# A change to a kernel

A Trainium2 kernel in Tile for eight cores. Each change is traced through the code before it is run; then its result is given, and at the end why.

## The inputs

From the reference program:

~~~python
D_MODEL = 1024
BATCH = 1
SEQ = 1024
DEPTH = 1
RET_HEADS = 4
RET_HD = 64
GDN_HEADS = 4
GDN_HD = 128
HG_HEADS = 4
HG_HD = 64
RET_W = RET_HEADS * RET_HD
GDN_W = GDN_HEADS * GDN_HD
HG_W = HG_HEADS * HG_HD
MIX_W = RET_W + GDN_W + HG_W
CHUNK = 64
CONV_W = 4
ROPE_BASE = 10000.0
N_GROUPS = 4
EXP_PER_GROUP = 8
N_EXPERTS = N_GROUPS * EXP_PER_GROUP
TOP_K = 2
D_EXPERT = 512
MOE_BLOCK = 256
EPS = 1e-6
_SPLITS = (RET_W,) * 4 + (GDN_W,) * 3 + (GDN_HEADS, GDN_HEADS, GDN_W) + (HG_W,) * 4
IN_W = sum(_SPLITS)
_SPLIT_IDX = tuple(int(v) for v in np.cumsum(_SPLITS)[:-1])
kernel_name = 'hybrid_ret_gdn_hgrn2_hmoe'
_drawn_inputs = setup_float32
def setup_float32(seed: int = 0) -> dict:
    key = jax.random.key(0)
    ks = jax.random.split(key, 20)
    f32 = jnp.float32
    def nrm(k, shape, scale):
        return jax.random.normal(k, shape, f32) * scale
    return {
        'x': nrm(ks[0], (BATCH, SEQ, D_MODEL), 1.0),
        'w_in': nrm(ks[1], (DEPTH, D_MODEL, IN_W), D_MODEL ** -0.5),
        'w_out': nrm(ks[2], (DEPTH, MIX_W, D_MODEL), MIX_W ** -0.5),
        'gdn_conv': nrm(ks[3], (DEPTH, CONV_W, 3 * GDN_W), CONV_W ** -0.5),
        'gdn_a_log': jnp.log(jax.random.uniform(ks[4], (DEPTH, GDN_HEADS), f32, 1.0, 16.0)),
        'gdn_dt_bias': nrm(ks[5], (DEPTH, GDN_HEADS), 0.5) - 2.0,
        'ret_norm': 1.0 + nrm(ks[6], (DEPTH, RET_W), 0.02),
        'gdn_norm': 1.0 + nrm(ks[7], (DEPTH, GDN_HD), 0.02),
        'hgrn_norm': 1.0 + nrm(ks[8], (DEPTH, HG_W), 0.02),
        'hgrn_lower_bounds': nrm(ks[9], (DEPTH, HG_W), 0.5),
        'attn_norm': 1.0 + nrm(ks[10], (DEPTH, D_MODEL), 0.02),
        'ffn_norm': 1.0 + nrm(ks[11], (DEPTH, D_MODEL), 0.02),
        'router_group': nrm(ks[12], (DEPTH, D_MODEL, N_GROUPS), D_MODEL ** -0.5),
        'router_expert': nrm(ks[13], (DEPTH, D_MODEL, N_EXPERTS), D_MODEL ** -0.5),
        'w_gate': nrm(ks[14], (DEPTH, N_EXPERTS, D_MODEL, D_EXPERT), D_MODEL ** -0.5),
        'w_up': nrm(ks[15], (DEPTH, N_EXPERTS, D_MODEL, D_EXPERT), D_MODEL ** -0.5),
        'w_down': nrm(ks[16], (DEPTH, N_EXPERTS, D_EXPERT, D_MODEL), D_EXPERT ** -0.5),
        'final_norm': 1.0 + nrm(ks[17], (D_MODEL,), 0.02),
    }
def setup_float32(seed=0):
    import zlib
    import numpy as np
    out = dict(_drawn_inputs(seed))
    spreads = {}
    factors = {'ret_norm': 16.064,
     'gdn_norm': 13.272,
     'hgrn_norm': 18.575,
     'final_norm': 8.275,
     'ffn_norm': 4.179}
    for name, (base, spread) in spreads.items():
        noise = np.random.default_rng([zlib.crc32(name.encode()), seed]).standard_normal(out[name].shape)
        drawn = base * np.exp(spread * noise) if base else spread * noise
        out[name] = jnp.asarray(drawn.astype(out[name].dtype))
    for name, factor in factors.items():
        out[name] = (out[name] * factor).astype(out[name].dtype)
    return out
def setup_inputs():
    return {k: jnp.asarray(v).astype(jnp.bfloat16) for k, v in setup_float32(0).items()}
~~~

## The kernel

This version passes the check below. Parts that the changes do not touch are left out, as marked.

~~~python
import math
import numpy as np
import ml_dtypes
import concourse.bass as bass
from concourse import mybir
from concourse.libnrt import PhysicalAddress, get_dma_mask_from_physical, logical_to_physical_core_id
from concourse.kernels.custom_comms.operand import DstId, remote_transfer
DT = mybir.dt
F32, F32R, BF, I32 = DT.float32, DT.float32r, DT.bfloat16, DT.int32
ACT = mybir.ActivationFunctionType
OP = mybir.AluOpType
AX = mybir.AxisListType
G8 = [list(range(8))]
EPS = 1e-6
NB = 4
CW = 1026
def input_shard_spec():
    ex = (None, ("core_a", "core_b", "hbm"), None, None)
    return {"w_gate": ex, "w_up": ex, "w_down": ex}
def _tables():
    s = np.arange(128)
    t = np.arange(128)
# ... lines 23 to 31 left out
    reset = np.tile((np.arange(512) % 32 != 0).astype(np.float32), (128, 1))
# ... lines 33 to 36 left out
    iota = np.tile(np.arange(128, dtype=np.float32), (128, 1))
    off = {}
    def pack(**parts):
        cols = 0
        for k, v in parts.items():
            off[k] = (cols, v.shape[1])
            cols += v.shape[1]
        return np.concatenate(list(parts.values()), 1)
# ... lines 45 to 47 left out
    for h in range(4):
# ... lines 49 to 54 left out
        gn = np.tile(np.exp(lg * 128 * np.arange(5))[None], (128, 1))
# ... lines 56 to 68 left out
def kernel(tc, ins, outs):
    _body(tc, ins, outs, None)
def _body(tc, ins, outs, probe):
# ... lines 72 to 81 left out
    NC_, NH, NV = const_np.shape[1], heads_np.shape[2], halves_np.shape[2]
    pid = sy.partition_id()
    h = pid & 3
    why = "core index is below 8"
    half = nc.s_assert_within(pid >> 2, 0, 1, skip_runtime_bounds_check_because=why)
    apid = a.partition_id()
    halfa = nc.s_assert_within(apid >> 2, 0, 1, skip_runtime_bounds_check_because=why)
    gpid = g.partition_id()
    hg = gpid & 3
    halfg = nc.s_assert_within(gpid >> 2, 0, 1, skip_runtime_bounds_check_because=why)
    st = ExitStack()
    P = st.enter_context(tc.sbuf_pool(name="main", bufs=1))
    D = st.enter_context(tc.tile_pool(name="dram", bufs=1, space=bass.MemoryType.DRAM))
    a_small = st.enter_context(tc.sbuf_pool(name="small", bufs=1))
    def cs(t, k, n=None):
        o, w = off[k]
        return t[:, o:o + (n or w)]
# ... lines 99 to 101 left out
    wo = P.tile([128, 4, 2, 1024], BF, name="wo")
    A = st.enter_context(tc.sbuf_pool(name="arena", bufs=1))
    M1_ctx = ExitStack()
    M1 = M1_ctx.enter_context(tc.sbuf_pool(name="mix1", bufs=1))
    Mx_ctx = ExitStack()
    M = Mx_ctx.enter_context(tc.sbuf_pool(name="mix", bufs=1))
    TM = Mx_ctx.enter_context(tc.sbuf_pool(name="tmp", bufs=3))
    xs = A.tile([128, 4, 1024], BF, name="xs", offset=32800)
    idb = P.tile([128, 3, 128], BF, name="idb")
    sy.dma_start(out=idb[:], in_=idb_d[:, :].rearrange("p (a b) -> p a b", a=3))
    for tt in range(4):
        e, hh = ((sy, half), (a, halfa))[tt % 2]
        e.dma_start(out=xs[:, tt, :], in_=x[0, bass.ds(hh * 512 + tt * 128, 128), :])
    rowa = a_small.tile([8, 128], BF, name="rowa")
    g.dma_start(out=rowa[:], in_=ins["attn_norm"][0, :].rearrange("(k p) -> k p", p=128))
    rows = a_small.tile([29, 128], BF, name="rows")
    g.memset(rows[:], 0.0)
    xh = a_small.tile([4, 1024], BF, name="xh")
    flag = P.tile([128, 1], F32, name="flag")
    g.dma_start(out=flag[:], in_=flag_d[bass.ds(halfg, 1), :].to_broadcast([128, 1]))
    g.dma_start(out=xh[:], in_=x[0, bass.ds(halfg * 508, 4), :])
    hp = P.tile([128, 2], BF, name="hp")
# ... lines 124 to 129 left out
    rrow = a_small.tile([1, 128], BF, name="rrow")
    g.dma_start(out=rrow[:, 0:64], in_=ins["ret_norm"][:, bass.ds(hg * 64, 64)])
    g.dma_start(out=rrow[:, 64:128], in_=ins["hgrn_norm"][:, bass.ds(hg * 64, 64)])
    W = A.tile([128, 8, CW], BF, name="W", offset=0)
# ... lines 134 to 137 left out
    K = P.tile([128, NC_], F32, name="K")
    sy.dma_start(out=K[:], in_=const_d[:, :])
    Kb = P.tile([128, constb_np.shape[1]], BF, name="Kb")
    sy.dma_start(out=Kb[:], in_=constb_d[:, :])
    KV = P.tile([128, NV], F32, name="KV")
    sy.dma_start(out=KV[0:64, :], in_=halves_d[bass.ds(half * 64, 64), :])
    KH = P.tile([128, NH], F32, name="KH")
    sy.dma_start(out=KH[:], in_=heads_d[bass.ds(h * 128, 128), :])
    wr = P.tile([128, 8, 36], BF, name="wr")
    xo = P.tile([128, 1024], BF, name="xo")
    wod = ins["w_out"]
    Ys = [D.tile([1024 + 512, 512], BF, name=f"Y{i}") for i in range(2)]
    hall = D.tile([8, 128, 1024], BF, name="hall")
    zt = P.tile([128, 1024], BF, name="zt")
    g.memset(zt[:], 0.0)
    def late_loads():
# ... lines 154 to 163 left out
        for e in range(2):
            w3[e] = (A.tile([128, 8, 512], BF, name=f"wg{e}", offset=e * 24576), A.tile([128, 8, 512], BF, name=f"wu{e}", offset=e * 24576 + 8192),
                     A.tile([128, 4, 1024], BF, name=f"wd{e}", offset=e * 24576 + 16384))
            load_expert(e)
    w3 = {}
    def load_expert(e):
        for t, n, k in zip(w3[e], ("w_gate", "w_up", "w_down"), (8, 8, 4)):
            src = ins[n][0, e].rearrange("(k p) f -> p k f", p=128)
            for i in range(4):
                sl = slice(i * k // 4, (i + 1) * k // 4)
                sy.dma_start(out=t[:, sl], in_=src[:, sl])
    ident = P.tile([128, 128], F32, name="identf")
    v.tensor_copy(ident[:], idb[:, 0, :])
    ident = ident[:]
    incl = cs(K, "incl")
    eps = P.tile([128, 4], F32, name="eps")
# ... lines 180 to 184 left out
    onesf = P.tile([128, 128], F32, name="onesf")
    v.memset(onesf[:], 1.0)
    onesr = P.tile([128, 128], F32R, name="onesr")
    v.tensor_copy(onesr[:], onesf[:])
    bones = P.tile([128, 128], F32, name="bones")
# ... lines 190 to 192 left out
    bonesr = P.tile([128, 128], F32R, name="bonesr")
    v.tensor_copy(bonesr[:], bones[:])
    PSctx = ExitStack()
    PS = PSctx.enter_context(tc.psum_pool(name="ps", bufs=3))
    PO = PSctx.enter_context(tc.psum_pool(name="po", bufs=1))
    def ps(shape=(128, 512), dt=F32, tag="g"):
        return PS.tile(list(shape), dt, name="ps" + tag, tag=tag)
    def ph_(shape=(128, 512), dt=F32):
        return ps(shape, dt, "h")
    def big(name, w=512, dt=F32):
        return M.tile([128, w], dt, name=name)
    def tmp(dt=F32, w=512, tag="t", p=128):
        return TM.tile([p, w], dt, name=tag, tag=tag, bufs={"t": 4, "cv": 3, "s2": 1, "u": 4}.get(tag, 2))
    def show(name, ap):
        if probe is not None:
            probe(nc, name, ap)
    sq = a_small.tile([128, 8], F32, name="sq")
    hi = A.tile([128, 8, 512], BF, name="xhi", offset=16416)
    lo = A.tile([128, 8, 512], BF, name="xlo", offset=24608)
    pr = ps((128, 32), BF)
    pe.transpose(pr[:, 0:8], rowa[:], idb[0:8, 0, 0:8])
    gc = P.tile([128, 32], F32, name="gc")
    v.tensor_copy(gc[:, 0:8], pr[:, 0:8])
    junk = A.tile([128, 1024], BF, name="junk", offset=40992)
    junkd = A.tile([128, 1024], BF, name="junkd", offset=43040)
# ... lines 218 to 222 left out
    for k in range(8):
        pt = ps((128, 512), BF, "gh"[k % 2])
        for tt in range(4):
            pe.transpose(pt[:, tt * 128:(tt + 1) * 128], xs[:, tt, k * 128:(k + 1) * 128], idb[:, 0, :])
        a.activation(hi[:, k, :], pt[:], ACT.Copy, scale=gc[:, k:k + 1])
        v.scalar_tensor_tensor(lo[:, k, :], pt[:], gc[:, k:k + 1], hi[:, k, :], op0=OP.mult, op1=OP.subtract)
    prr = ps((128, 32), BF)
    pe.transpose(prr[:, 0:29], rows[:], idb[0:29, 0, 0:29])
    pe.transpose(prr[:, 30:31], rrow[:], idb[0:1, 0, 0:1])
    v.tensor_copy(gc[:, 8:29], prr[:, 8:29])
    v.tensor_copy(gc[:, 30:31], prr[:, 30:31])
    rs = a_small.tile([128, 4], F32, name="rs")
    a.activation(rs[:], sq[:, 0:4], ACT.Ln, scale=1.0 / 1024, bias=eps_c)
    a.activation(rs[:], rs[:], ACT.Exp, scale=-0.5)
    xhf = M1.tile([4, 1024], F32, name="xhf", tag="craw")
    sqh = a_small.tile([4, 2], F32, name="sqh")
# ... lines 239 to 242 left out
    R = M1.tile([128, 512], F32, name="R")
# ... lines 244 to 251 left out
    hhi = a_small.tile([128, 8, 4], BF, name="hhi")
    hlo = a_small.tile([128, 8, 4], BF, name="hlo")
    hft = a_small.tile([128, 8, 4], F32, name="hft")
# ... lines 255 to 258 left out
    raw = M1.tile([128, 3, 516], F32, name="raw")
    def fproj(o, tag):
        p = PO.tile([128, 512], F32, name="pj" + tag, tag=tag) if tag[0] == "o" else ps(tag=tag)
        for k in range(8):
            pe.matmul(p[:], W[:, k, o:o + 128], hi[:, k, :], start=k == 0, stop=False)
            pe.matmul(p[:], W[:, k, o:o + 128], lo[:, k, :], start=False, stop=k == 7)
        return p
    vab = M1.tile([128, 4, 130], F32, name="vab")
    craw = M1.tile([128, 2, 512], F32, name="craw")
    def conv_in(i):
        p = fproj(i * 128, "g")
        v.tensor_tensor(raw[:, i, 3:515], p[:], R[:], op=OP.mult)
        p = ph_((128, 4))
        for k in range(8):
            pe.matmul(p[:], W[:, k, i * 128:(i + 1) * 128], hhi[:, k, :], start=k == 0, stop=False)
            pe.matmul(p[:], W[:, k, i * 128:(i + 1) * 128], hlo[:, k, :], start=False, stop=k == 7)
        v.tensor_copy(raw[:, i, 0:3], p[:, 1:4])
# ... lines 276 to 284 left out
    def silu(dst, src, gain=None, tag="t"):
        e = tmp(tag=tag)
        v.tensor_scalar(e[:], src, -80.0, None, op0=OP.max)
        a.activation(e[:], e[:], ACT.Exp, scale=-1.0)
        a.activation(e[:], e[:], ACT.Ln, bias=one_c)
        a.activation(e[:], e[:], ACT.Exp, scale=-1.0)
        if gain is None:
            v.tensor_tensor(dst, src, e[:], op=OP.mult)
        else:
            v.scalar_tensor_tensor(dst, src, gain, e[:], op0=OP.mult, op1=OP.mult)
    cq = {}
    def conv(i):
        c = tmp(tag="cv")
        a.activation(c[:], raw[:, i, 0:512], ACT.Copy, scale=gc[:, 16 + 4 * i:17 + 4 * i])
        for j in range(1, 4):
            if i < 2:
                v.scalar_tensor_tensor(c[:], raw[:, i, j:j + 512], gc[:, 16 + 4 * i + j:17 + 4 * i + j], c[:], op0=OP.mult, op1=OP.add)
            else:
                w_ = tmp()
                a.activation(w_[:], raw[:, i, j:j + 512], ACT.Copy, scale=gc[:, 16 + 4 * i + j:17 + 4 * i + j])
                g.tensor_tensor(c[:], c[:], w_[:], op=OP.add)
        silu(c[:], c[:])
        cq[i] = c
    kq = M.tile([128, 2, 512], F32, name="kq")
    def l2norm(i, dst):
        s2 = tmp(F32R, tag="s2")
        a.activation(s2[:], cq[i][:], ACT.Square)
        p = ps()
        pe.matmul(p[:], onesr[:], s2[:], start=True, stop=True)
        rr = tmp()
        a.activation(rr[:], p[:], ACT.Ln, bias=eps_c)
        if i == 0:
            a.activation(rr[:], rr[:], ACT.Exp, scale=-0.5, bias=lnq_c)
        else:
            a.activation(rr[:], rr[:], ACT.Exp, scale=-0.5)
        v.tensor_tensor(kq[:, dst, :], cq[i][:], rr[:], op=OP.mult)
# ... lines 321 to 324 left out
    sp = a_small.tile([128, 10, 4], F32, name="sp")
    spz, spa, spl = sp[:, 0:2, :], sp[:, 2:4, :], sp[:, 4:6, :]
    v.tensor_scalar(sp[:, 0, :], vab[:, :, 128], hp[:, 1:2], None, op0=OP.add)
    v.tensor_scalar(sp[:, 1, :], vab[:, :, 129], -1.0, None, op0=OP.mult)
    v.scalar_tensor_tensor(spa, spz, -1.0, spz, op0=OP.mult, op1=OP.max)
    a.activation(spl, spa, ACT.Exp, scale=-1.0)
    a.activation(spl, spl, ACT.Ln, bias=one_c)
    v.scalar_tensor_tensor(spa, spz, 0.0, spl, op0=OP.max, op1=OP.add)
    nea = a_small.tile([128, 1], F32, name="nea")
    a.activation(nea[:], hp[:, 0:1], ACT.Exp)
# ... lines 335 to 341 left out
    Gc = a_small.tile([128, 8], F32, name="Gc")
    v.tensor_copy(Gc[:], pg[:])
    ekd = a_small.tile([128, 4], F32, name="ekd")
    v.tensor_tensor(ekd[:], Gc[:, 4:8], Gc[:, 0:4], op=OP.subtract)
    a.activation(ekd[:], ekd[:], ACT.Exp)
    eGl = a_small.tile([128, 8], F32, name="eGl")
    a.activation(eGl[:], Gc[:], ACT.Exp)
    beg = a_small.tile([128, 4], F32, name="beg")
# ... lines 350 to 364 left out
    def m4(ap):
        return ap.unsqueeze(1).to_broadcast([128, 4, 128])
    def r4(ap):
        return ap.rearrange("p (a b) -> p a b", a=4)
    BG = tmp()
    v.tensor_tensor(BG[:], Df[:], pB[:], op=OP.mult)
    show("kq", kq[:].rearrange("p a b -> p (a b)"))
    AT = big("AT")
    kdq = M.tile([128, 4, 2, 128], F32, name="kdq")
# ... lines 374 to 384 left out
    rhs2 = M.tile([128, 4, 2, 128], F32, name="rhs2")
# ... lines 386 to 390 left out
    def c4(ap):
        return ap.unsqueeze(2).to_broadcast([128, 4, 128])
# ... lines 393 to 398 left out
    identr = P.tile([128, 128], F32R, name="identr")
    v.tensor_copy(identr[:], ident)
    TTf = M.tile([128, 512], F32, name="TTf")
    Ts = []
    def m2(ap):
        return ap.unsqueeze(1).to_broadcast([128, 2, 128])
    def r2(ap):
        return ap.rearrange("p (a b) -> p a b", a=2)
    def th(tag):
        return TM.tile([128, 256], F32R, name=tag, tag=tag, bufs=2)
    for hh in range(2):
        LT, T, TT = th(f"LT{hh}"), th(f"T{hh}"), th(f"TT{hh}")
# ... lines 411 to 419 left out
    for li in range(1, 7):
        for hh in range(2):
            T, TT = Ts[hh]
            LT = th(f"LT{hh}")
# ... lines 424 to 429 left out
            X = th(f"X{hh}")
# ... lines 431 to 445 left out
    TT = TTf
    uw = M.tile([128, 4, 2, 128], F32, name="uw", tag="kq")
# ... lines 448 to 455 left out
    PT = M.tile([128, 512], F32, name="PT", tag="GamT")
    QtT = M.tile([128, 512], F32, name="QtT", tag="AT")
# ... lines 458 to 469 left out
    SP = [None]
    fin = M.tile([128, 192], F32, name="fin")
    for n in range(4):
# ... lines 473 to 485 left out
        else:
            s_ = M.tile([128, 256], F32, name=f"SP{n}")
# ... lines 488 to 493 left out
    rot = M1.tile([64, 2, 512], F32, name="rot", tag="zraw")
    sy.dma_start(out=rot[0:32], in_=craw[32:64])
    a.dma_start(out=rot[32:64], in_=craw[0:32])
    qk = M.tile([128, 2, 512], F32, name="qkr")
    t1 = tmp(tag="u")
    for i in range(2):
        g.tensor_tensor(qk[0:64, i, :], craw[0:64, i, :], KV[0:64, 0:512], op=OP.mult)
        g.tensor_tensor(t1[0:64, :], rot[:, i, :], KV[0:64, 512:1024], op=OP.mult)
        g.tensor_tensor(qk[0:64, i, :], qk[0:64, i, :], t1[0:64, :], op=OP.add)
    B = slice(64, 128)
    t2, t3, t4 = tmp(tag="u"), big("gcum"), tmp(tag="u")
# ... lines 505 to 508 left out
    v.scalar_tensor_tensor(t4[B, :], hfv, 0.0, t2[B, :], op0=OP.min, op1=OP.subtract)
    v.tensor_scalar(t4[B, :], t4[B, :], -10.0, None, op0=OP.max)
    v.tensor_tensor_scan(t3[B, :], cs(Kb, "reset")[B, :], t4[B, :], 0.0, op0=OP.mult, op1=OP.add)
    v.scalar_tensor_tensor(t2[B, :], hfv, 0.0, t2[B, :], op0=OP.max, op1=OP.add)
    kg = qk[B, 1, :]
    a.activation(kg, t2[B, :], ACT.Exp, scale=-1.0)
    e = tmp(tag="u")
    v.tensor_scalar(e[B, :], craw[B, 0, :], -80.0, None, op0=OP.max)
    a.activation(e[B, :], e[B, :], ACT.Exp, scale=-1.0)
    a.activation(e[B, :], e[B, :], ACT.Ln, bias=one_c[B])
# ... lines 519 to 523 left out
    E = tmp(tag="u")
# ... lines 525 to 534 left out
    for lv in range(2):
        qab = M.tile([128, 2, 512], F32, name="qab")
# ... lines 537 to 545 left out
        for tt in range(4):
            sl = slice(tt * 128, tt * 128 + 128)
            pe.matmul(p[:, sl], qab[B, 1, sl], qab[B, 0, sl], start=True, stop=True)
        v.copy_predicated(r4(att[:]), m4(cs(K, ("m0", "m1")[lv])).bitcast(I32), r4(p[:]))
    gl = a_small.tile([128, 16], F32, name="gl")
    v.tensor_copy(gl[B, :], g32[:, :, 31])
# ... lines 552 to 557 left out
    egl = a_small.tile([128, 16], F32, name="egl")
    a.activation(egl[B, :], gl[B, :], ACT.Exp)
    cumg = a_small.tile([128, 17], F32, name="cumg")
    v.memset(cumg[B, 0:1], 0.0)
    v.tensor_tensor_scan(cumg[B, 1:17], onesf[B, 0:16], gl[B, :], 0.0, op0=OP.mult, op1=OP.add)
    Fm = a_small.tile([128, 16], F32, name="Fm")
    a.activation(Fm[B, :], cumg[B, 0:16], ACT.Exp)
# ... lines 565 to 573 left out
    bv = M.tile([128, 4, 320], F32, name="bv")
# ... lines 575 to 577 left out
    pc = ph_()
    for tt in range(4):
        sl = slice(tt * 128, tt * 128 + 128)
        pe.matmul(pc[:, sl], qk[0:64, 1, sl], qk[0:64, 0, sl], start=True, stop=True)
    sc = big("sc")
    v.tensor_tensor(r4(sc[:]), r4(pc[:]), m4(KH[:, 0:128]), op=OP.mult)
    S = M.tile([128, 16, 64], F32, name="S")
    v.memset(S[B, 0, :], 0.0)
    v.memset(S[0:64, 0, :], 0.0)
    for tt in range(4):
        p = ph_((128, 320))
        pe.matmul(p[:], kt[:, tt * 128:(tt + 1) * 128], bv[:, tt, :], start=True, stop=True)
        dst = S[0:64, tt + 1, :] if tt < 3 else fin[0:64, 128:192]
        v.scalar_tensor_tensor(dst, S[0:64, tt, :], KH[0:64, 769:770], p[0:64, 0:64], op0=OP.mult, op1=OP.add)
        for u in range(4):
            n = tt * 4 + u
            dst = S[B, n + 1, :] if n < 15 else fin[B, 128:192]
            v.scalar_tensor_tensor(dst, S[B, n, :], egl[B, n:n + 1], p[B, 64 + u * 64:128 + u * 64], op0=OP.mult, op1=OP.add)
    show("fin", fin[:])
    rec = M1.tile([128, 8, 192], F32, name="rec", tag="raw")
    with tc.collective(replica_groups=G8, shared_outs=[rec[:]], sems=1) as cc:
        (r_,) = cc.sems
        inc = cc.remote_dma_broadcast_einops(rec[:], fin[:], remote_sem=r_, repeat="R p f -> S p R f")
        cc.wait_inc(r_, inc, acquire=[rec[:]])
    zraw = M1.tile([128, 2, 512], F32, name="zraw", tag="zraw")
    for i in range(2):
        p = fproj(640 + 128 * i, ("oT", "oR")[i])
        v.tensor_tensor(zraw[:, i, :], p[:], R[:], op=OP.mult)
    late_loads()
    gz, gr = zraw[:, 0, :], zraw[:, 1, :]
    silu(gz, gz, gc[:, 28:29], tag="u")
    silu(gr, gr, gc[:, 30:31], tag="u")
    oT = PO.tile([128, 512], F32, name="oT", tag="oT")
    pe.matmul(oT[:], zt[:, 0:128], zt[:, 0:512], start=True, stop=False)
    pW = ps()
    Wx = M.tile([128, 512], F32, name="Wx", tag="eGrow")
    for n in range(4):
        sl = slice(n * 128, n * 128 + 128)
        pe.matmul(oT[:, sl], uw[:, n, 0, :], kdq[:, n, 1, :], start=False, stop=False)
        if n:
            pe.matmul(oT[:, sl], SP[n][:, 0:128], QtT[:, sl], start=False, stop=False)
            pe.matmul(pW[:, sl], SP[n][:, 128:256], QtT[:, sl], start=True, stop=True)
    a.activation(Wx[:, 0:128], QtT[:, 0:128], ACT.Copy)
    a.activation(Wx[:, 128:512], pW[:, 128:512], ACT.Copy)
    oR = PO.tile([128, 512], F32, name="oR", tag="oR")
    pe.matmul(oR[:], zt[:, 0:128], zt[:, 0:512], start=True, stop=False)
    for tt in range(4):
        sl = slice(tt * 128, tt * 128 + 128)
        pe.matmul(oR[0:64, sl], vab[:, tt, 0:64], sc[:, sl], start=False, stop=False)
        pe.matmul(oR[0:64, sl], S[0:64, tt, :], qe[0:64, sl], start=False, stop=False)
        pe.matmul(oR[B, sl], vab[:, tt, 64:128], att[:, sl], start=False, stop=False)
        for u in range(4):
            n = tt * 4 + u
            cl = slice(n * 32, n * 32 + 32)
            pe.matmul(oR[B, cl], S[B, n, :], qe[B, cl], start=False, stop=False)
    vp = v.partition_id()
    Sin = M.tile([128, 192], F32, name="Sin")
    v.tensor_scalar(Sin[:], rec[:, bass.ds(vp & 3, 1), :].rearrange("p a b -> p (a b)"), flag[:], None, op0=OP.mult)
    bd = M.tile([128, 128], F32, name="bd")
    g.memset(bd[:], 0.0)
    v.tensor_copy(bd[0:64, 0:64], Sin[0:64, 128:192])
    v.tensor_copy(bd[B, 64:128], Sin[B, 128:192])
    pe.matmul(oT[:], Sin[:, 0:128], Wx[:], start=False, stop=True)
    pe.matmul(oR[:], bd[:], qx[:], start=False, stop=True)
    snd = M1.tile([128, 8, 2, 2, 64], BF, name="snd", tag="craw")
    for i, (o, gate, on, hd) in enumerate(((oT, gz, onesr, 128), (oR, gr, bonesr, 64))):
        s2 = tmp(F32R, tag="s2")
        a.activation(s2[:], o[:], ACT.Square)
        p = ps()
        pe.matmul(p[:], on[:], s2[:], start=True, stop=True)
        rr = tmp()
        a.activation(rr[:], p[:], ACT.Ln, scale=1.0 / hd, bias=eps_c)
        a.activation(rr[:], rr[:], ACT.Exp, scale=-0.5)
        m = tmp()
        v.tensor_tensor(m[:], o[:], gate, op=OP.mult)
        v.tensor_tensor(m[:], m[:], rr[:], op=OP.mult)
        show("mixed%d" % i, m[:])
        mv = m[:].rearrange("p (s t) -> p s t", s=8)
        a.activation(snd[:, :, i, 0, :], mv, ACT.Copy)
        v.tensor_tensor(snd[:, :, i, 1, :], mv, snd[:, :, i, 0, :], op=OP.subtract)
    A2 = a_small
    rcv = A2.tile([128, 8, 2, 2, 64], BF, name="rcv")
    with tc.collective(replica_groups=G8, shared_outs=[rcv[:]], sems=1) as cc:
        (r_,) = cc.sems
        inc = cc.remote_dma_broadcast_einops(rcv[:].rearrange("p r a b t -> p r (a b t)"), snd[:].rearrange("p r a b t -> p r (a b t)"), remote_sem=r_, rearrange="R p S f -> S p R f")
        cc.wait_inc(r_, inc, acquire=[rcv[:]])
    Mx_ctx.close()
    M1_ctx.close()
    N_ctx = ExitStack()
    N = N_ctx.enter_context(tc.sbuf_pool(name="moe", bufs=1, reuse_waits="tile"))
    N2 = N_ctx.enter_context(tc.sbuf_pool(name="moe2", bufs=2, reuse_waits="tile"))
    for e in (2, 3):
        w3[e] = (N.tile([128, 8, 512], BF, name=f"wg{e}"), N.tile([128, 8, 512], BF, name=f"wu{e}"), N.tile([128, 4, 1024], BF, name=f"wd{e}"))
    ffb = N.tile([128, 1024], BF, name="ffb")
    sy.dma_start(out=ffb[:], in_=ins["ffn_norm"][:, :].to_broadcast([128, 1024]))
    load_expert(2)
    load_expert(3)
    fnb = N.tile([128, 1024], BF, name="fnb")
    sy.dma_start(out=fnb[:], in_=ins["final_norm"][:].unsqueeze(0).to_broadcast([128, 1024]))
    gwr = N.tile([128, 8, 36], F32, name="gwr")
    v.tensor_tensor(gwr[:], wr[:], gc[:, 8:16].unsqueeze(2).to_broadcast([128, 8, 36]), op=OP.mult)
    h1 = N.tile([128, 1024], F32, name="h1")
    hr = N.tile([128, 1024], BF, name="hr")
    h1T = N.tile([128, 8, 128], F32, name="h1T")
    sm = N.tile([128, 64], F32, name="sm")
    junk3 = N.tile([128, 1024], BF, name="junk3")
    Wd = N.tile([128, 40], F32, name="Wd")
    v.memset(Wd[:], 0.0)
    Wall = N.tile([128, 8, 40], F32, name="Wall")
    mx = N.tile([128, 4, 2, 2, 128], BF, name="mx")
    for hf_ in range(2):
        (v.tensor_copy if hf_ else a.copy)(mx[:, :, :, :, hf_ * 64:hf_ * 64 + 64].rearrange("p h a b t -> p (h a b) t"),
                                           rcv[:, hf_ * 4:hf_ * 4 + 4].rearrange("p h a b t -> p (h a b) t"))
    with tc.collective(replica_groups=G8, shared_outs=[Wall[:], hall[:]], sems=3) as cc:
        sems = list(cc.sems)
        incs = []
        for nh in range(2):
            p = ps()
            ns = slice(nh * 512, nh * 512 + 512)
            for c in range(16):
                hh, i, q = c // 4, (c // 2) % 2, c % 2
                pe.matmul(p[:], mx[:, hh, i, q, :], wo[:, hh, i, ns], start=c == 0, stop=c == 15)
            v.tensor_tensor(h1[:, ns], p[:], xo[:, ns], op=OP.add)
            v.tensor_tensor(hr[:, ns], h1[:, ns], ffb[:, ns], op=OP.mult)
            incs.append(cc.remote_dma_broadcast_einops(hall[:, :, ns], hr[:, ns], remote_sem=sems[nh], repeat="R p f -> S R p f"))
            a.activation(junk3[:, ns], h1[:, ns], ACT.Square, accum_out=sm[:, nh:nh + 1])
            p = ph_()
            for k in range(4):
                pe.transpose(p[:, k * 128:(k + 1) * 128], h1[:, (nh * 4 + k) * 128:(nh * 4 + k + 1) * 128], ident)
            a.activation(h1T[:, nh * 4:nh * 4 + 4, :].rearrange("p a b -> p (a b)"), p[:], ACT.Copy)
        show("h1", h1[:])
        pl = ps((128, 36))
        for k in range(8):
            pe.matmul(pl[:], h1T[:, k, :], gwr[:, k, :], start=k == 0, stop=k == 7)
        v.tensor_tensor(sm[:, 2:3], sm[:, 0:1], sm[:, 1:2], op=OP.add)
        rs2 = Wd[:, 32:33]
        a.activation(sm[:, 2:3], sm[:, 2:3], ACT.Ln, scale=1.0 / 1024, bias=eps_c)
        a.activation(rs2, sm[:, 2:3], ACT.Exp, scale=-0.5)
        lg = N.tile([128, 36], F32, name="lg")
        v.tensor_scalar(lg[:], pl[:], rs2, None, op0=OP.mult)
        show("lg", lg[:])
        gmx = sm[:, 3:4]
        v.tensor_reduce(gmx, lg[:, 0:4], axis=AX.X, op=OP.max)
        goh = sm[:, 4:8]
        v.tensor_scalar(goh, lg[:, 0:4], gmx, None, op0=OP.is_equal)
        gsc = sm[:, 40:44]
        v.tensor_tensor_scan(gsc, onesf[:, 0:4], goh, 0.0, op0=OP.mult, op1=OP.add)
        v.scalar_tensor_tensor(goh, gsc, 1.0, goh, op0=OP.is_equal, op1=OP.mult)
        ge = sm[:, 8:12]
        v.tensor_scalar(ge, lg[:, 0:4], gmx, None, op0=OP.subtract)
        gs = sm[:, 12:13]
        a.activation(ge, ge, ACT.Exp, accum_out=gs)
        msk = N.tile([128, 32], F32, name="msk")
        m48 = msk[:].rearrange("p (a b) -> p a b", b=8)
        v.tensor_scalar(sm[:, 36:40], goh, 1e30, -1e30, op0=OP.mult, op1=OP.add)
        v.tensor_tensor(m48, lg[:, 4:36].rearrange("p (a b) -> p a b", b=8), goh.unsqueeze(2).to_broadcast([128, 4, 8]), op=OP.mult)
        v.tensor_tensor(m48, m48, sm[:, 36:40].unsqueeze(2).to_broadcast([128, 4, 8]), op=OP.add)
        m8 = sm[:, 16:24]
        v.max(m8, msk[:])
        d21 = sm[:, 24:25]
        v.tensor_tensor(d21, sm[:, 17:18], sm[:, 16:17], op=OP.subtract)
        lastexp = a.activation(d21, d21, ACT.Exp)
        v.scalar_tensor_tensor(sm[:, 25:26], d21, 1.0, gs, op0=OP.add, op1=OP.mult)
        p12 = sm[:, 28:30]
        v.reciprocal(p12[:, 0:1], sm[:, 25:26])
        v.tensor_tensor(p12[:, 1:2], p12[:, 0:1], d21, op=OP.mult)
        Wt = N.tile([128, 2, 32], F32, name="Wt")
        for i in range(2):
            v.tensor_scalar(Wt[:, i, :], msk[:], sm[:, 16 + i:17 + i], p12[:, i:i + 1], op0=OP.is_equal, op1=OP.mult)
        v.tensor_tensor(Wd[:, 0:32], Wt[:, 0, :], Wt[:, 1, :], op=OP.add)
        show("Wd", Wd[:])
        incs.append(cc.remote_dma_broadcast_einops(Wall[:], Wd[:], remote_sem=sems[2], repeat="R p f -> S p R f"))
        for nh in range(2):
            cc.wait_inc(sems[nh], incs[nh], acquire=[hall[:, :, nh * 512:nh * 512 + 512]])
        cc.wait_inc(sems[2], incs[2], acquire=[Wall[:]])
    PSctx.close()
    def act_set_after(name, inst):
        pl_ = a.preload_act_table_set(name)
        tc.add_manual_dep(pl_.ins, inst.ins.name, mybir.DependencyInfo(mybir.DependencyClass.NoSync, mybir.DependencyReason.DATA), reason="table set order")
    act_set_after("silu_and_others", lastexp)
    P2ctx = ExitStack()
    Q = P2ctx.enter_context(tc.psum_pool(name="q", bufs=8))
    def q8(shape, dt=F32):
        return Q.tile(list(shape), dt, name="q", tag="q")
    def fl(ap):
        return ap.rearrange("p a b -> p (a b)")
    W4 = N.tile([128, 8, 4], F32, name="W4")
    v.tensor_copy(W4[:], Wall[:, :, bass.ds(vp * 4, 4)])
    mk = N.tile([128, 8, 4], BF, name="mk")
    v.tensor_scalar(mk[:], W4[:], 0.0, None, op0=OP.is_gt)
    pp = q8((128, 8, 4))
    pe.matmul(fl(pp[:]), idb[:, 2, :], fl(mk[:]), start=True, stop=False)
    for i in range(7):
        pe.matmul(pp[:, i + 1:8, :], idb[:, 1, :], mk[:, i:i + 1, :].to_broadcast([128, 7 - i, 4]), start=False, stop=i == 6)
    pos = N.tile([128, 8, 4], F32, name="pos")
    pen = N.tile([128, 8, 4], F32, name="pen")
    v.tensor_scalar(pen[:], mk[:], -1e6, 1e6, op0=OP.mult, op1=OP.add)
    v.tensor_tensor(pos[:], pp[:], pen[:], op=OP.add)
    posb = N.tile([128, 8, 4], BF, name="posb")
    v.tensor_copy(posb[:], pos[:])
    info = N.tile([128, 8, 4, 7], BF, name="info")
    g.iota(info[:, :, :, 0], [[128, 8], [0, 4]], base=0, channel_multiplier=0, allow_small_or_imprecise_dtypes=True)
    g.iota(info[:, :, :, 1], [[0, 8], [0, 4]], base=0, channel_multiplier=1, allow_small_or_imprecise_dtypes=True)
    g.memset(info[:, :, :, 6], 1.0)
    rsw = Wall[:, :, 32:33].to_broadcast([128, 8, 4])
    g.tensor_copy(info[:, :, :, 2], W4[:])
    g.tensor_tensor(info[:, :, :, 3], W4[:], info[:, :, :, 2], op=OP.subtract)
    g.tensor_copy(info[:, :, :, 4], rsw)
    g.tensor_tensor(info[:, :, :, 5], rsw, info[:, :, :, 4], op=OP.subtract)
    trash = N.tile([128, 4], F32, name="trash")
    g.iota(trash[:], [[128, 4]], base=1024, channel_multiplier=1, allow_small_or_imprecise_dtypes=True)
    iob = N.tile([128, 128], BF, name="iob")
    g.iota(iob[:], [[1, 128]], base=0, channel_multiplier=0, allow_small_or_imprecise_dtypes=True)
    hrows = hall[:].rearrange("r p f -> (r p) f")
    def dispatch(e):
        oh = N2.tile([128, 8, 128], BF, name="oh", tag="oh")
        v.tensor_tensor(oh[:], iob[:].unsqueeze(1).to_broadcast([128, 8, 128]), posb[:, :, e:e + 1].to_broadcast([128, 8, 128]), op=OP.is_equal)
        pi = q8((128, 7))
        for j in range(8):
            pe.matmul(pi[:], oh[:, j, :], info[:, j, e, :], start=j == 0, stop=j == 7)
        ix = N2.tile([128, 12], F32, name="ix", tag="ix", bufs=4)
        ii = N2.tile([128, 2], I32, name="ii", tag="ii", bufs=4)
        v.tensor_copy(ix[:, 0:7], pi[:])
        v.tensor_tensor(ii[:, 0:1], ix[:, 0:1], ix[:, 1:2], op=OP.add)
        xe = N2.tile([128, 1024], BF, name="xe", tag="xe", bufs=4)
        g.indirect_dma_start(out=xe[:], out_offset=None, in_=hrows, in_offset=bass.IndirectOffsetOnAxis(ap=ii[:, 0:1], axis=0))
        v.tensor_tensor(ix[:, 7:9], ix[:, 2:6:2], ix[:, 3:6:2], op=OP.add)
        v.tensor_scalar(ix[:, 9:10], ix[:, 6:7], -1.0, 1.0, op0=OP.mult, op1=OP.add)
        v.tensor_tensor(ix[:, 10:11], ix[:, 0:1], ix[:, 1:2], op=OP.add)
        v.scalar_tensor_tensor(ii[:, 1:2], ix[:, 9:10], trash[:, e:e + 1], ix[:, 10:11], op0=OP.mult, op1=OP.add)
        return ix, ii, xe
    def gathered(d):
        ix, ii, xe = d
        xs_ = N2.tile([128, 1024], BF, name="xs_", tag="xs_")
        a.activation(xs_[:, 0:512], xe[:, 0:512], ACT.Copy, scale=ix[:, 8:9])
        v.tensor_scalar(xs_[:, 512:1024], xe[:, 512:1024], ix[:, 8:9], None, op0=OP.mult)
        xT = N2.tile([128, 8, 128], BF, name="xT", tag="xT", bufs=4)
        pt = q8((128, 8, 128), BF)
        for k in range(8):
            pe.transpose(pt[:, k, :], xs_[:, k * 128:(k + 1) * 128], idb[:, 0, :])
        a.activation(xT[:, 0:4], pt[:, 0:4], ACT.Copy)
        v.tensor_copy(xT[:, 4:8], pt[:, 4:8])
        return xT
    def gate_up(e, xT):
        wge, wue, wde = w3[e]
        pgt_, pup = q8((128, 4, 128)), q8((128, 4, 128))
        for w_, p in ((wge, pgt_), (wue, pup)):
            for f in range(4):
                for k in range(8):
                    pe.matmul(p[:, f, :], w_[:, k, f * 128:(f + 1) * 128], xT[:, k, :], start=k == 0, stop=k == 7)
        sg = N2.tile([128, 4, 128], BF, name="sg", tag="sg")
        hT = N2.tile([128, 4, 128], BF, name="hT", tag="hT")
        i_ = a.activation(sg[:], pgt_[:], ACT.Silu)
        v.tensor_tensor(hT[:], sg[:], pup[:], op=OP.mult)
        return hT, i_
    def down(e, hT, d):
        ix, ii, xe = d
        ye = N2.tile([128, 2, 512], BF, name="ye", tag="ye")
        for nh in range(2):
            pd = q8((128, 512))
            for f in range(4):
                pe.matmul(pd[:], hT[:, f, :], w3[e][2][:, f, nh * 512:(nh + 1) * 512], start=f == 0, stop=f == 3)
            if nh:
                a.activation(ye[:, nh, :], pd[:], ACT.Copy, scale=ix[:, 7:8])
            else:
                v.tensor_scalar(ye[:, nh, :], pd[:], ix[:, 7:8], None, op0=OP.mult)
            g.indirect_dma_start(out=Ys[nh][:], out_offset=bass.IndirectOffsetOnAxis(ap=ii[:, 1:2], axis=0), in_=ye[:, nh, :], in_offset=None, compute_op=OP.add)
    ds_ = [dispatch(e) for e in range(4)]
    xts = [gathered(d) for d in ds_]
    hts = {}
    for e in range(5):
        if e < 4:
            hts[e], silu_i = gate_up(e, xts[e])
        if e:
            down(e - 1, hts[e - 1], ds_[e - 1])
    act_set_after("natural_log_exp_and_others", silu_i)
    ry = A.tile([128, 8, 1024], BF, name="ry", offset=24576)
    fo = A.tile([128, 8, 1024], BF, name="fo", offset=0)
    rys = [ry[:, 0:4, :].rearrange("p a (b c) -> p (a b) c", c=512), ry[:, 4:8, :].rearrange("p a (b c) -> p (a b) c", c=512)]
    with tc.collective(replica_groups=G8, shared_outs=[ry[:]], sems=2) as cc:
        sems = list(cc.sems)
        incs = [cc.remote_dma_broadcast_einops(rys[nh], Ys[nh][0:1024, :].rearrange("(s p) f -> s p f", p=128), remote_sem=sems[nh], rearrange="R S p f -> S p R f") for nh in range(2)]
        v.memset(fo[:], 0.0)
        for nh in range(2):
            cc.wait_inc(sems[nh], incs[nh], acquire=[rys[nh]])
        for nh in range(2):
            p = q8((128, 512))
            ns = slice(nh * 512, nh * 512 + 512)
            for r in range(8):
                pe.matmul(p[:], idb[:, 0, :], rys[nh][:, r, :], start=r == 0, stop=r == 7)
            v.tensor_tensor(h1[:, ns], h1[:, ns], p[:], op=OP.add)
            a.activation(junk3[:, ns], h1[:, ns], ACT.Square, accum_out=sm[:, 30 + nh:31 + nh])
    show("h2", h1[:])
    rs3 = sm[:, 32:33]
    v.tensor_tensor(rs3, sm[:, 30:31], sm[:, 31:32], op=OP.add)
    a.activation(rs3, rs3, ACT.Ln, scale=1.0 / 1024, bias=eps_c)
    a.activation(rs3, rs3, ACT.Exp, scale=-0.5)
    ob = N.tile([128, 1024], BF, name="ob")
    v.scalar_tensor_tensor(ob[:], h1[:], rs3, fnb[:], op0=OP.mult, op1=OP.mult)
    with tc.collective(replica_groups=G8, shared_outs=[fo[:]], sems=1) as cc:
        (r_,) = cc.sems
        for arm in tc.SwitchCoreId([mybir.EngineType.Pool], n=512):
            rank = arm.logical % 8
            ph0 = logical_to_physical_core_id(arm.logical - rank, arm.node_id_4, trn_type="TRN2")
            free = get_dma_mask_from_physical(arm.pa.phys, ph0)
            mask = sum(1 << q for q in [q for q in range(16) if free >> q & 1][:8])
            pa = PhysicalAddress.from_phys(ph0)
            cc.remote_dma_fused([remote_transfer(dst_ids=[DstId(rid=pa.rid, pnc=pa.pnc)], dma_engine_mask=mask, remote_sem=r_.sem, src=ob[:], dst=fo[:, rank, :])])
            if rank == 0:
                cc.wait_inc(r_, 64, acquire=[fo[:]])
    out = outs[0]
    for hf_ in range(2):
        (sy, a)[hf_].dma_start(out=out[0, hf_ * 512:(hf_ + 1) * 512, :].rearrange("(r p) f -> p r f", p=64), in_=fo[hf_ * 64:hf_ * 64 + 64])
    P2ctx.close()
    N_ctx.close()
    st.close()
~~~

## The check

Each version is built for the chip and then run in the instruction-level simulator with its race detector on. The run must end, and the outputs must be finite and agree with the reference within bounds. A version can fail by a data race, a semaphore race, a deadlock, NaN or inf, wrong values, a read of memory that it has not written, or a refusal by the build. The simulator fills memory that was never written with NaN and refuses most reads of bytes that still belong to an earlier tile. Tile gives a tile its slot at its first write; tiles of one tag take their slots in the order in which the code first writes them, while other ready work may be reordered; a deadlock over slots is found when the kernel is built. The race detector takes semaphore waits and drains, with what follows from them, as order. Queue order serves between TensorE's matmuls and transposes, except in the row-tile case below; on another engine it does not order a compute instruction's write after an earlier compute instruction's read, whatever the distance. It also counts as data races, when nothing orders them, two engines on one PSUM bank and 32-partition quadrant, reads included; two matmuls from different row tiles of one tiling mode into one bank and quadrant; and two Pool instructions in which different Q7 cores both read or both write the same 16 partitions, the cores being counted from each operand's start partition. A wait on an engine's compute instruction covers its earlier compute instructions. Most reads of SBUF or PSUM bytes last written under another tensor's name are refused, padding included.

## Change 1, to the kernel above

~~~diff
--- before.py
+++ after.py
@@ -775,6 +775,13 @@
     v.tensor_tensor(pos[:], pp[:], pen[:], op=OP.add)
     posb = N.tile([128, 8, 4], BF, name="posb")
     v.tensor_copy(posb[:], pos[:])
+    pcn = q8((128, 4))
+    for i in range(8):
+        pe.matmul(pcn[:], idb[:, 1, :], mk[:, i, :], start=i == 0, stop=i == 7)
+    nrf = N.tile([128, 2], F32, name="nrf")
+    v.tensor_reduce(nrf[:, 0:1], pcn[:], axis=AX.X, op=OP.max)
+    nri = N.tile([128, 1], I32, name="nri")
+    v.tensor_scalar(nri[:], nrf[:, 0:1], 127.0, None, op0=OP.add)
     info = N.tile([128, 8, 4, 7], BF, name="info")
     g.iota(info[:, :, :, 0], [[128, 8], [0, 4]], base=0, channel_multiplier=0, allow_small_or_imprecise_dtypes=True)
     g.iota(info[:, :, :, 1], [[0, 8], [0, 4]], base=0, channel_multiplier=1, allow_small_or_imprecise_dtypes=True)
@@ -789,17 +796,17 @@
     iob = N.tile([128, 128], BF, name="iob")
     g.iota(iob[:], [[1, 128]], base=0, channel_multiplier=0, allow_small_or_imprecise_dtypes=True)
     hrows = hall[:].rearrange("r p f -> (r p) f")
-    def dispatch(e):
+    def dispatch(e, sfx="", nb=4):
         oh = N2.tile([128, 8, 128], BF, name="oh", tag="oh")
         v.tensor_tensor(oh[:], iob[:].unsqueeze(1).to_broadcast([128, 8, 128]), posb[:, :, e:e + 1].to_broadcast([128, 8, 128]), op=OP.is_equal)
         pi = q8((128, 7))
         for j in range(8):
             pe.matmul(pi[:], oh[:, j, :], info[:, j, e, :], start=j == 0, stop=j == 7)
-        ix = N2.tile([128, 12], F32, name="ix", tag="ix", bufs=4)
-        ii = N2.tile([128, 2], I32, name="ii", tag="ii", bufs=4)
+        ix = N2.tile([128, 12], F32, name="ix", tag="ix" + sfx, bufs=nb)
+        ii = N2.tile([128, 2], I32, name="ii", tag="ii" + sfx, bufs=nb)
         v.tensor_copy(ix[:, 0:7], pi[:])
         v.tensor_tensor(ii[:, 0:1], ix[:, 0:1], ix[:, 1:2], op=OP.add)
-        xe = N2.tile([128, 1024], BF, name="xe", tag="xe", bufs=4)
+        xe = N2.tile([128, 1024], BF, name="xe", tag="xe" + sfx, bufs=nb)
         g.indirect_dma_start(out=xe[:], out_offset=None, in_=hrows, in_offset=bass.IndirectOffsetOnAxis(ap=ii[:, 0:1], axis=0))
         v.tensor_tensor(ix[:, 7:9], ix[:, 2:6:2], ix[:, 3:6:2], op=OP.add)
         v.tensor_scalar(ix[:, 9:10], ix[:, 6:7], -1.0, 1.0, op0=OP.mult, op1=OP.add)
@@ -843,6 +850,14 @@
                 v.tensor_scalar(ye[:, nh, :], pd[:], ix[:, 7:8], None, op0=OP.mult)
             g.indirect_dma_start(out=Ys[nh][:], out_offset=bass.IndirectOffsetOnAxis(ap=ii[:, 1:2], axis=0), in_=ye[:, nh, :], in_offset=None, compute_op=OP.add)
     ds_ = [dispatch(e) for e in range(4)]
+    cnt = nc.values_load(nri[0:1, 0:1], min_val=127, max_val=1151, skip_runtime_bounds_check_because="an expert has at most 1024 tokens")
+    with tc.If(cnt > 255):
+        with tc.For_i(1, cnt >> 7):
+            v.tensor_scalar(pos[:], pos[:], -128.0, None, op0=OP.add)
+            v.tensor_copy(posb[:], pos[:])
+            for e in range(4):
+                d = dispatch(e, "o", 1)
+                down(e, gate_up(e, gathered(d))[0], d)
     xts = [gathered(d) for d in ds_]
     hts = {}
     for e in range(5):
~~~

### Trace

1. Hunks in order.
 - Hunk 1: one PSUM tile `pcn` from `q8`, eight matmuls, new tiles `nrf` [128,2] F32 and `nri` [128,1] I32 in N, one reduce and one tensor_scalar on Vector.
 - Hunk 2: `dispatch(e, sfx="", nb=4)`; tags become "ix"+sfx, "ii"+sfx, "xe"+sfx with `bufs=nb`. The default call keeps the old tags and counts.
 - Hunk 3: after the four dispatches, a register load `cnt`, an `If`, and a `For_i` that rewrites `pos` and `posb` and runs dispatch, gathered, gate_up and down per expert under tags ixo, iio, xeo with one slot each. It also uses oh, xs_, xT, sg, hT, ye and q.

2. Is `pcn` the token count per expert? `pe.matmul(pcn[:], idb[:, 1, :], mk[:, i, :], start=i == 0, stop=i == 7)` puts a [128,4] moving operand through 128 stationary columns into [128,4] fp32, 16 bytes of one bank. The contents of `idb[:, 1, :]` are left out. Its use in `pos`, where block i adds to every later block i+1..7, makes sense as a block total only for a matrix of ones, while slot 2 makes the within-block prefix. Trip 0 clears and writes, trip 3 adds, trip 7 closes the group: each output partition holds the sum over 1024 tokens. The prefix group is complete in its own tile, and two live tiles never share a bank, so the start of this group clears no bits of the other.

3. Are the Vector operands legal? `v.tensor_reduce(nrf[:, 0:1], pcn[:], axis=AX.X, op=OP.max)` has one PSUM input, reduced along the free dimension. `nrf` column 1 is never written and never read, since the next line takes `nrf[:, 0:1]`. `nri` is an int32 output of an fp32 add; the value is at most 1151, below 2^24, so exact. The kernel already makes I32 outputs from fp32 in `ii[:, 0:1]`. All 128 partitions are written, and the load reads `nri[0:1, 0:1]`, which is covered.

4. Trip arithmetic. With a maximum of 64 tokens, cnt = 191, not above 255: no trip. With 128, cnt = 255: not taken, and positions 0..127 fill the first pass. With 129, cnt = 256, 256>>7 = 2, and the loop from 1 to 2 runs once. With 256, cnt = 383, >>7 = 2: one trip. With 257, cnt = 384, >>7 = 3: two trips. With 1024, cnt = 1151, >>7 = 8: seven extra trips. No edge is off by one, and the declared range 127..1151 covers every count.

5. Does the rewritten position give the right rows? Each trip does `v.tensor_scalar(pos[:], pos[:], -128.0, ...)` in fp32, then the cast to bf16. Suspicion: bf16 holds integers exactly only to 256. A position 300 becomes 172 on trip 1, exact; 1000 becomes 872, which rounds to a nearby number still far above 127. On the trip that brings a position to 0..127 it is exact. Earlier positions become negative and match no `iob` entry. Unselected tokens sit near 1e6 and stay there after seven subtractions. The subtraction works on fp32 `pos`, so rounding does not accumulate.

6. The accumulated output in the loop. An empty row has `ix[:, 6]` = 0, so `ii[:, 1]` becomes trash 1024 + 128e + p, at most 1024+384+127 = 1535 inside the 1536 rows of Ys. Its row index in hall is 0 and its weight is 0, so it adds zero to a trash row. Within one DMA the destinations are distinct: real tokens differ, and trash rows differ by p. Across DMAs the Trainium skill (DMA page) warns that an accumulate loses another write that lands between its read and write; here both are instructions on the same tile `Ys[nh]`, which Tile orders through its access history, by completion semaphores. The clearing of Ys is in `late_loads`, partly left out; it precedes both paths.

7. Can the slots deadlock? Inside a trip: dispatch(0) takes ixo, iio, xeo. gathered(0) reads xeo and ix column 8. gate_up uses two q slots, down uses two more. dispatch(1) then needs the single ixo slot, whose last reader is `ix[:, 7:8]` in down(0), and the iio slot, last read by the scatters of down(0); all of these are earlier in code and wait on nothing from dispatch(1). The same holds for e = 3, and for e = 0 of the next trip. The four first-pass dispatches keep ix, ii, xe in four slots under other tags, so the loop asks nothing of them. Had the loop shared tag "ix", four slots would still be held for `ds_` while a fifth was asked for; `"ix" + sfx` closes that.

8. Other shared tags. xT has four slots: the loop takes one per expert, each consumed in its own gate_up, and after the block the four of `xts` find them free. xs_, sg, hT and ye have two each and are released at down. q has eight: `pp` and `pcn` end before the loop and the `pi` tiles end at their copies. At most a few are live at once, and none spans the If.

9. Does anything in the If spoil later state when not taken? The lines after it read `ds_`, w3, idb and Ys. `pos` and `posb` are not read after the block. No tile written only inside the block is read outside it, so no NaN fill reaches an output. First readers of the weights move textually into the block; a wait made only on the untaken path would not serve the later path, and Tile's join of the branches must account for that. The printed lines contain no hand-written semaphore for it.

10. Cores may take different branches. The block holds no collective, so no peer counts on it; the next collective sends Ys after local accumulation. `hall` is already acquired on both halves before the block. `vp` is only used before it.

11. Activation tables. `act_set_after("silu_and_others", lastexp)` is before the block, and the log set hangs on `silu_i`, which is assigned in the later loop since the block takes `[0]` of gate_up. The Silu in the block falls between the two, and Copy is filler in every set by the Trainium skill (ScalarE page).

12. Control operands. `cnt` feeds `If(cnt > 255)` and `For_i(1, cnt >> 7)`; a shift of a register value is already used as `pid >> 2`. The step is omitted in `For_i`; the printed code does not show its default. The loop body is long, and its back edge is a barrier with semaphore reset, which is slow but orders everything.

13. Space. xeo adds 2048 bytes per partition, ixo, iio, nrf and nri a few padded small rows: about 2.5 KiB in the moe pools. The total cannot be formed, because the constant widths are left out. No printed line shows it exceeded.

14. Weighing. The arithmetic of the branch, its slots, its rows and its operands all close. The riskiest access is the accumulate into `Ys` inside a conditional loop, followed by the unconditional one; the shared tile `Ys[nh]` orders them. With about 64 tokens per expert on average the branch is probably skipped, and if taken it only adds rows that the first pass omits. What remains open is the builder's treatment of the nested block and the unseen space total. The expected result is a version that ends with correct outputs.

Verdict before the run: it passes the check (chance of passing: 72 in 100).

### Result

The version passed the check.

## Why change 1 passed

A near version deadlocked:

~~~text
concourse.bass_interp.DeadlockException: Deadlock detected!
Tile fo_2469 (needed by I-2474, InstMemset from kernel.py::875) is waiting for a slot of tag 'offset=0 bytes=16384 bufs=1 align_bytes=32' of pool 'arena' (bufs=1); live tiles on the bytes of that tag's free slots: wg0_1091, wu0_1092.
Tile ry_2468 (needed by I-2470, InstRemoteDMABroadcastHostgenTriggerAnt from kernel.py::872) is waiting for a slot of tag 'offset=24576 bytes=16384 bufs=1 align_bytes=32' of pool 'arena' (bufs=1); live tiles on the bytes of that tag's free slots: wg1_1106, wu1_1107.
[cut]
~~~

From that version to this one:

~~~diff
--- before.py
+++ after.py
@@ -797,5 +797,5 @@
     g.iota(iob[:], [[1, 128]], base=0, channel_multiplier=0, allow_small_or_imprecise_dtypes=True)
     hrows = hall[:].rearrange("r p f -> (r p) f")
-    def dispatch(e):
+    def dispatch(e, sfx="", nb=4):
         oh = N2.tile([128, 8, 128], BF, name="oh", tag="oh")
         v.tensor_tensor(oh[:], iob[:].unsqueeze(1).to_broadcast([128, 8, 128]), posb[:, :, e:e + 1].to_broadcast([128, 8, 128]), op=OP.is_equal)
@@ -803,9 +803,9 @@
         for j in range(8):
             pe.matmul(pi[:], oh[:, j, :], info[:, j, e, :], start=j == 0, stop=j == 7)
-        ix = N2.tile([128, 12], F32, name="ix", tag="ix", bufs=4)
-        ii = N2.tile([128, 2], I32, name="ii", tag="ii", bufs=4)
+        ix = N2.tile([128, 12], F32, name="ix", tag="ix" + sfx, bufs=nb)
+        ii = N2.tile([128, 2], I32, name="ii", tag="ii" + sfx, bufs=nb)
         v.tensor_copy(ix[:, 0:7], pi[:])
         v.tensor_tensor(ii[:, 0:1], ix[:, 0:1], ix[:, 1:2], op=OP.add)
-        xe = N2.tile([128, 1024], BF, name="xe", tag="xe", bufs=4)
+        xe = N2.tile([128, 1024], BF, name="xe", tag="xe" + sfx, bufs=nb)
         g.indirect_dma_start(out=xe[:], out_offset=None, in_=hrows, in_offset=bass.IndirectOffsetOnAxis(ap=ii[:, 0:1], axis=0))
         v.tensor_tensor(ix[:, 7:9], ix[:, 2:6:2], ix[:, 3:6:2], op=OP.add)
@@ -857,5 +857,5 @@
             v.tensor_copy(posb[:], pos[:])
             for e in range(4):
-                d = dispatch(e)
+                d = dispatch(e, "o", 1)
                 down(e, gate_up(e, gathered(d))[0], d)
     xts = [gathered(d) for d in ds_]
~~~

The place most easily broken is the slot count of `ix`, `ii` and `xe`. `ds_ = [dispatch(e) for e in range(4)]` fills all four slots of each tag. They stay live past the `If`, because `xts = [gathered(d) for d in ds_]` and the later `down(e - 1, hts[e - 1], ds_[e - 1])` read them.

In the near version, the loop's `d = dispatch(e)` asks for a fifth slot of the same tags. A slot frees only after readers that come after the `If`, and these cannot go ahead of it, because the later `gathered` and `down` read `xe` and `ix` as they write `xs_` and `ye` tiles, which take their slots behind those of the loop; Tile schedules the `If` as a unit, so the wait closes on itself.

The printed message is cut after two waiting tiles, and the tags `ix`, `ii` and `xe` do not appear in that part. `fo` waits on `wg0` and `wu0`, and `ry` waits on `wg1` and `wu1`. These weights are still live, likely because the expert loop after the `If` that last reads them was never reached.

Here `dispatch(e, "o", 1)` takes `ixo`, `iio` and `xeo`, with one slot each. Their last readers are in the same expert's `gathered` and `down`, which precede the next dispatch. The rule that tiles of one tag share `bufs` slots comes from Tile. Whether the simulated inputs entered the loop is not printed.

On a chip. No chip run of this version is shown, and a pass in the simulator leaves that open.

The trace in hindsight. Step 7 decided it, and it also named the near version's fault: "four slots would still be held for `ds_` while a fifth was asked for".

Step 5 is false in "1000 becomes 872, which rounds to a nearby number": bf16 spacing from 512 to 1024 is 4, and 872 = 4 × 218 is exact.

Step 8 is false in that `xs_` and `sg` are "released at down": `xs_` is last read by the transposes in `gathered`, and `sg` by the multiply in `gate_up`. Both end earlier, so its conclusion stands.

Step 13's "about 2.5 KiB" recounts, padded to 32 bytes, as 2048 + 64 + 32 + 32 + 32 = 2208 bytes.

The pass settles the open space total and the build of the nested `If` and `For_i`. It does not settle loop arithmetic if no core took the branch. Step 2 leaned on the left-out `idb` contents, and step 6 on the left-out clearing of `Ys`.

To carry over. To carry over: when a rare-case block reuses a helper that allocates tagged tiles, check whether tiles of those tags are still live for readers after the block; if all slots are held, giving the block its own tags is one cure, as `"ix" + sfx` gives here.
